# A change to a kernel

A Trainium2 kernel in raw Bass. Each change is traced through the code before it is run; then its result is given, and at the end why.

## The inputs

From the reference program:

~~~python
D_MODEL = 1024
BATCH = 1
SEQ = 256
DEPTH = 2
N_HEADS = 16
N_KV_HEADS = 4
HEAD_DIM = D_MODEL // N_HEADS
GROUP = N_HEADS // N_KV_HEADS
QKV_DIM = (N_HEADS + 2 * N_KV_HEADS) * HEAD_DIM
ROT_DIM = HEAD_DIM // 4
ROPE_THETA = 500000.0
MOBA_BLOCK = 256
MOBA_TOPK = 3
MOBA_QCHUNK = 16
SWA_WINDOW = 128
D_FF = 3584
N_EXPERTS = 8
TOP_K = 2
PLE_DIM = 256
LN_EPS = 1e-5
N_EVEN = (DEPTH + 1) // 2
N_ODD = DEPTH // 2
DN_HEADS = 4
DN_HEAD_DIM = 128
DN_WIDTH = DN_HEADS * DN_HEAD_DIM
DN_CONV = 4
DN_CHUNK = 64
SWA_HEADS = 8
SWA_HEAD_DIM = 64
SWA_WIDTH = SWA_HEADS * SWA_HEAD_DIM
DILATED_CONFIGS = ((128, 1), (512, 4), (2048, 16))
ATTN_BLOCK = 128
ROPE_DIM = SWA_HEAD_DIM // 4
D_MIX = DN_WIDTH + SWA_WIDTH
IN_SPLITS = (3 * DN_WIDTH, DN_WIDTH, DN_HEADS, DN_HEADS, SWA_WIDTH, SWA_WIDTH, SWA_WIDTH)
IN_WIDTH = sum(IN_SPLITS)
D_FF_2 = 2816
FFN_CONV = 3
NORM_EPS = 1e-6
_drawn_inputs = setup_inputs
def setup_inputs(seed=0):
    out = dict(first_inputs(seed))
    for name, value in second_inputs(seed + 1).items():
        if name != "x":
            out[name + "_2"] = value
    return out
def setup_inputs(seed=0):
    import zlib
    import numpy as np
    out = dict(_drawn_inputs(seed))
    spreads = {}
    factors = {'sinks': 5.671, 'post_ffn_norm_2': 3.32}
    for name, (base, spread) in spreads.items():
        noise = np.random.default_rng([zlib.crc32(name.encode()), seed]).standard_normal(out[name].shape)
        drawn = base * np.exp(spread * noise) if base else spread * noise
        out[name] = __import__('jax').numpy.asarray(drawn.astype(out[name].dtype))
    for name, factor in factors.items():
        out[name] = (out[name] * factor).astype(out[name].dtype)
    return out
~~~

## The kernel

This version passes the check below. Parts that the changes do not touch are left out, as marked.

~~~python
from contextlib import ExitStack
import numpy as np
import concourse.bass as bass
from concourse import mybir
F32R = mybir.dt.float32r
F32 = mybir.dt.float32
I32 = mybir.dt.int32
ALU = mybir.AluOpType
ACT = mybir.ActivationFunctionType
AXX = mybir.AxisListType.X
P = 128
S = 256
NT = S // P
DM = 1024
KC = DM // P
NHEAD = 16
DH = 64
# ... lines 18 to 22 left out
RAW = 6
# ... lines 24 to 40 left out
    def both(rule):
        return np.concatenate([rule(q0 - k0), rule(q1 - k1)], axis=1)
# ... lines 43 to 74 left out
    at, cols, n = {}, [], 0
    for name, a in parts.items():
        a = np.asarray(a, dtype=np.float32)
        at[name] = (n, a.shape[1])
# ... lines 79 to 87 left out
        self.turn, self.marked, self.seen = None, None, 0
# ... lines 89 to 94 left out
        self.events, self.turn = events, turn
    def __enter__(self):
        self.events.turn, self.events.marked = self.turn, {}
# ... lines 98 to 102 left out
        ev.turn = ev.marked = None
# ... lines 104 to 107 left out
        self.sem = events.ctx.enter_context(events.nc.semaphore(self.name)) if step else None
# ... lines 109 to 111 left out
    def mark(self, *key):
        self.n += self.step or 1
        if self.ev.marked is not None:
            self.ev.marked[self] = self.ev.marked.get(self, 0) + (self.step or 1)
            self.ev.plan.in_loop.add((self.name, key))
        self.ev.plan.value[self.name, key] = self.n
        return self.sem, self.step
    def at(self, *key):
        value = self.ev.plan.value
        v = value[self.name, key] if self.ev.plan.counted else value.get((self.name, key), 1)
        if self.counts:
            self.ev.seen = max(self.ev.seen, v + (self.ev.turn is None and (self.name, key) in self.ev.plan.in_loop)
                               * (NE - 1) * self.ev.plan.per.get(self.name, 0))
        if self.ev.turn is not None:
            return self.sem, v + self._turns()
        if (self.name, key) in self.ev.plan.in_loop:
            v += (NE - 1) * self.ev.plan.per.get(self.name, 0)
        return self.sem, v
# ... lines 130 to 143 left out
    def mark(self, *key):
        use = 1
        for before, n in self.ev.plan.opens.get(self.name, ()):
            if before < self.ev.seen:
                use = max(use, n)
        self.ev.plan.value[self.name, key] = use
        if self.ev.marked is not None:
            self.ev.plan.in_loop.add((self.name, key))
        return self.sem, 1
def build_program(nc, A, plan, debug=None):
    cst_np, cst_at = constants()
    NC = cst_np.shape[1]
    with ExitStack() as ctx:
        def sb(name, shape, dt=F32):
            return ctx.enter_context(nc.sbuf_tensor(name, shape, dt))
# ... lines 159 to 162 left out
        X = sb("X", [P, NT, DM])
        R = sb("R", [P, NT, DM])
        xT = [sb(f"xT_{part}", [P, KC, S], F32R) for part in ("hi", "lo")]
        aT = [sb(f"aT_{part}", [P, KC, S], F32R) for part in ("hi", "lo")]
# ... lines 167 to 169 left out
        msk = sb("msk", [P, 1024])
# ... lines 171 to 176 left out
        def carve(start, shapes):
# ... lines 178 to 185 left out
                out[name] = ap
                at += n
# ... lines 188 to 198 stand in the diff
        diag = R[:, 0, 0:NT * P].rearrange("p (t n) -> p t n", n=P)
        dn["vb"] = Rf[:, 0:1024].rearrange("p (a n) -> p a n", n=P)
        dn["kbg"] = Rf[:, 1024:1536].rearrange("p (a n) -> p a n", n=P)
        dn["kdec"] = Rf[:, 1536:2048].rearrange("p (a n) -> p a n", n=P)
# ... lines 203 to 218 left out
        bank = [ctx.enter_context(nc.psum_tensor(f"bank{b}", [P, 512], F32)) for b in range(8)]
# ... lines 220 to 222 left out
        ident, ones = C("ident"), C("ones")
        used = [0]
        def sm(*shape):
            n = int(np.prod(shape))
            ap = small[:, used[0]:used[0] + n]
            used[0] += n
            if len(shape) > 1:
                letters = "abcd"[:len(shape)]
                ap = ap.rearrange("p (" + " ".join(letters) + ") -> p " + " ".join(letters),
                                  **{c: s for c, s in zip(letters[1:], shape[1:])})
            return ap
        cos1, sin1 = sm(NT, 8), sm(NT, 8)
# ... lines 235 to 241 stand in the diff
        m1, m2, w1, w2 = sm(NT), sm(NT), sm(NT), sm(NT)
        memb, gates, posx = sm(NT, NE), sm(NT, NE), sm(NT, NE + 1)
        pcol, pcol2, gcol = sm(NT), sm(NT), sm(NT)
        flag_f = sm(1)
        tick = sm(9)
# ... lines 247 to 250 left out
        nsink = sm(NHEAD)
# ... lines 252 to 264 left out
            E.groups = Groups(ev, "groups", 1)
# ... lines 266 to 272 left out
        M = events("")
# ... lines 274 to 282 left out
        mask_in = ev.new("mask_loaded", 16)
# ... lines 284 to 287 left out
        probs, roped, maxed, exped = ev.new("probs"), ev.new("roped"), ev.new("maxed"), ev.new("exped")
# ... lines 289 to 293 left out
        def overflow_done():
            return V.free[3].at("ovf", "own", "sc", 1, 1)
        wo_halves = [("wo", t, nb, 2 * nb + t, (nb, t)) for nb in range(2) for t in range(NT)]
        y_halves = [("y", t, nb, 2 * t + nb, (t, nb)) for t in range(NT) for nb in range(2)]
# ... lines 298 to 304 stand in the diff
                    yield from [(("wo", L, i), "wu_out", (L - 2, i)) for i in range(4)]
                if L == 1:
                    yield (("experts",), None, None)
# ... lines 308 to 332 left out
        TURN = len(EXPERT)
        assert TURN % RAW == 0 and TURN % SPLIT == 0
        unit_at, n = {}, 0
        for key, arr, idx in stream_order():
# ... lines 337 to 344 left out
        after = expert_base + NE * TURN
# ... lines 346 to 359 left out
        def index(key, base=None):
            return unit_at[key] if base is None else base + order.index(key)
        order = [k for k, _, _ in EXPERT]
        def unit(E, pe, key, base=None):
# ... lines 364 to 372 left out
        def split_hi(E, ac, i):
            src = wait_loaded(E, ac, i)
# ... lines 375 to 384 left out
        def ahead(E, split, eng, key, base=None):
# ... lines 386 to 400 left out
        block = ctx.enter_context(nc.Block())
        @block.sync
        def _(sp):
            sp.dma_start(Rf, A["xT"].rearrange("p c n -> p (c n)")).then_inc(*first_x.mark())
            for key, arr, idx in stream_order():
                if key == ("experts",):
# ... lines 407 to 419 left out
                    with sp.Fori(0, NE) as e:
                        with ev.loop(e):
                            for j, (ekey, earr, eidx) in enumerate(EXPERT):
                                i = expert_base + j
                                sem, v = M.lo.at("unit", expert_base + (j - RAW) % TURN)
# ... lines 425 to 434 left out
                src = A[arr][idx] if len(idx) > 1 else A[arr][idx[0]]
# ... lines 436 to 440 left out
        def _(gp):
# ... lines 442 to 446 left out
            def load_vec(v):
                s = v % VSLOTS
                if v >= VSLOTS:
                    old = v - VSLOTS
                    if old >= 8:
                        gp.wait_ge(*x_ready.at(2, "mix" if old == 8 else "ffn", 1))
                    elif old % 2 == 0:
                        gp.wait_ge(*vec_used.at(old))
                    else:
                        gp.wait_ge(*x_ready.at(old // 4, "mix" if old % 4 == 1 else "ffn", 1))
                gp.dma_start(vec[:, s, :], A["vecs"][v]).then_inc(*vecs[s].mark())
            def load_mask(n):
                gp.dma_start(msk[:, :], A["masks"][n]).then_inc(*mask_in.mark())
            def load_layer(L):
                gp.wait_ge(*params.last())
# ... lines 462 to 464 left out
            gp.dma_start(cst[:, :], A["cst"]).then_inc(*consts.mark())
            load((pos_i[:, :], A["positions"], ("pos",)), (sinks, A["sinks"], ("sinks",)))
            load_mask(0)
            gp.wait_ge(*params.last())
            load((X[:, :, :], A["x"].rearrange("(t p) d -> p t d", p=P), ("X",)),
                 (alog, A["alog"], ("alog",)), (dtb, A["dtb"], ("dtb",)), (wr[:, :, :], A["wr"], ("wr",)))
# ... lines 471 to 477 stand in the diff
                gp.wait_ge(*params.last())
# ... lines 479 to 482 left out
            load_layer(2)
# ... lines 484 to 490 stand in the diff
                    load_mask(3)
                    gp.wait_ge(*x_ready.at(2, "ffn", 1))
                    load_layer(3)
            if debug:
                k = 0
                for L, w in debug["dump"]:
                    gp.wait_ge(*x_ready.at(L, w, 1))
                    gp.dma_start(A["dbg"][k].rearrange("(t p) d -> p t d", p=P), X[:, :, :]).then_inc(*stored.mark("dbg", k))
                    k += 1
        @block.tensor
        def _(pe):
            def open_bank(E, b):
                before, n = E.free[b].opened(E.groups)
                if before:
                    pe.wait_ge(E.free[b].sem, n)
                return bank[b]
            def transposes(stage, ready, scaled=False):
                for t in range(NT):
                    pe.wait_ge(*ready(t))
                    for g in range(2):
                        o = open_bank(M, 2 * t + g)
                        for c in range(4):
                            dst, src = o[:, c * P:(c + 1) * P], X[:, t, (4 * g + c) * P:(4 * g + c + 1) * P]
# ... lines 514 to 528 left out
            def part(name, L, units, n, lhs, b0, i, t):
                key = (units, L, 2 * n + i)
                u = unit(M, pe, key)
                o = open_bank(M, b0 + t) if i == 0 else bank[b0 + t]
                for kc in range(4 * i, 4 * i + 4):
                    mm = mm3(o[:, :], [a[:, kc, t * P:(t + 1) * P] for a in lhs],
                             [w[:, (kc % 4) * 512:(kc % 4 + 1) * 512] for w in u], kc == 0, kc == KC - 1)
                last = (name, L, n, t) if i else ("unit",) + key
                if i or t:
                    mm.then_inc(*M.groups.mark(*last))
                if t:
                    released(M, unit_at[key], *last)
            def linear(name, L, blocks, lhs, units=None):
                for n in range(blocks):
                    for i in range(2):
                        for t in range(NT):
                            part(name, L, units or name, n, lhs, (2 * n) % 4, i, t)
            def features(o, key_a, key_b, cols, name_a, names_b):
                for i, key in enumerate((key_a, key_b)):
                    u = unit(M, pe, key)
                    for half in range(2):
                        for m in range(2):
                            for kc in range(4 * i, 4 * i + 4):
                                c0 = (kc % 4) * 512 + cols(half, m)
                                mm = mm3(o[half][:, m * S:(m + 1) * S], [w[:, c0:c0 + P] for w in u],
                                         [a[:, kc, :] for a in xT], kc == 0 and m == 0, kc == KC - 1, lone=False)
                        if i == 1:
                            mm.then_inc(*M.groups.mark(*names_b[half]))
                    if i == 0:
                        mm.then_inc(*M.groups.mark(*name_a))
# ... lines 559 to 612 stand in the diff
                        if stage[0] < 2:
                            pe.wait_ge(*M.free[2 * t + g].at("xT", stage, t, g))
# ... lines 615 to 652 left out
                nc.tensor.matmul(o[:, 0:NE], C("before"), memb[:, 0, :], start=True, stop=True)
                nc.tensor.matmul(o[:, NE:2 * NE], ones, memb[:, 0, :], start=True, stop=False)
                nc.tensor.matmul(o[:, NE:2 * NE], C("before"), memb[:, 1, :], start=False, stop=True)
# ... lines 656 to 698 left out
                def turn(f):
                    pe.wait_ge(*E.free[5 + 2 * (f % 2)].at(tag, "h", f))
                    o = open_bank(E, 2 + f % 2)
                    for c in range(4):
                        mm = nc.tensor.transpose(o[:, c * P:(c + 1) * P], moe["h"][:, f % 2, c * P:(c + 1) * P], ident)
                    mm.then_inc(*E.groups.mark(tag, "tr", f))
# ... lines 705 to 738 left out
            def delta(L):
# ... lines 740 to 864 left out
                for t in range(NT):
# ... lines 866 to 869 left out
                    mm.then_inc(*M.groups.mark("oT", L, t))
            for L in range(2):
# ... lines 872 to 875 left out
                else:
# ... lines 877 to 888 stand in the diff
                if L == 0:
# ... lines 890 to 912 left out
                for nb in range(2):
                    for t in range(NT):
                        o = open_bank(M, 4 + 2 * nb + t)
                        for kc in range(2):
                            mm = nc.tensor.matmul(o[:, :], pT[:, kc, t * P:(t + 1) * P],
                                                  u[:, kc * DM + nb * 512:kc * DM + (nb + 1) * 512],
                                                  start=(kc == 0), stop=(kc == 1))
                        mm.then_inc(*M.groups.mark("pp", L, nb, t))
                released(M, unit_at["pp", L], "pp", L, 1, 1)
            for L in range(2, 4):
                keep_warm(WARM_PLE if L == 2 else WARM_RMS, 0 if L == 2 else 6)
# ... lines 924 to 936 stand in the diff
                dense_ffn(L)
        @block.scalar
        def _(ac):
            def wait_self(E=M):
                ac.wait_ge(*E.act.last())
            def walk(*key):
                ahead(M, split_hi, ac, key)
            def copy_T(stage, L):
                for t in range(NT):
                    for g in range(2):
                        if L < 2:
                            ac.wait_ge(*M.groups.at("tx", stage, t, g))
                            src = bank[2 * t + g][:, :].rearrange("p (c n) -> p c n", n=P)
                        else:
                            ac.wait_ge(*M.free[2 * t + g].at("xT", stage, t, g))
                            src = turned_in[:, 2 * t + g, :, :]
                        nc.scalar.copy(xT[0][:, 4 * g:4 * g + 4, t * P:(t + 1) * P], src) \
                            .then_inc(*M.act.mark("xT", stage, t, g))
            def block_out(name, L, n, b0, dst, scale=1.0):
                for t in range(NT):
# ... lines 957 to 1003 stand in the diff
            def sum_squares(L, which, src, ready):
                if M.act.n:
                    wait_self()
                for t in range(NT):
                    ac.wait_ge(*ready(t))
# ... lines 1009 to 1013 left out
            def half_squares(L, which, halves):
                wait_self()
                for name, t, nb, b, key in halves:
                    ac.wait_ge(*M.groups.at(name, L, *key))
                    nc.scalar.activation(junk[:, t, nb * 512:(nb + 1) * 512], bank[b][:, :], ACT.Square,
                                         accum_out=ss[:, t, nb:nb + 1]).then_inc(*M.act.mark("sq", L, which, nb, t))
                root(L, which, ss[:, :, 0], 1.0 / DM, C("rms_eps"))
            def dense_act(L):
                n = FFN_STEPS[L]
                for s in range(n):
# ... lines 1024 to 1037 left out
                    for half, buf in enumerate((ffn["cbg"], ffn["cbv"])):
                        ac.wait_ge(*M.groups.at("gu", L, s, half))
                        for m in range(2):
                            c = half * 22 + 2 * s + m
                            ins = nc.scalar.activation(buf[:, s % 2, m, :], bank[b + half][:, m * S:(m + 1) * S], ACT.Identity,
                                                       bias=fcw[:, c, 3:4], scale=fcw[:, c, 2:3])
# ... lines 1044 to 1060 left out
            def experts(E, tag, base):
                def walk(*key):
                    ahead(E, split_hi, ac, key, base)
# ... lines 1064 to 1077 left out
                def turned(f):
                    ac.wait_ge(*E.groups.at(tag, "tr", f))
                    if f >= 2:
                        ac.wait_ge(*E.groups.at(tag, "dn", f - 2))
                    nc.scalar.copy(hTe[0][:, f % 2, :], bank[2 + f % 2][:, :]).then_inc(*E.act.mark(tag, "hTe", f))
# ... lines 1083 to 1100 left out
            def delta(L):
# ... lines 1102 to 1158 left out
                for t in range(NT):
                    ac.wait_ge(*M.free[t].at("grow", L, t))
                    for h in range(DN_H):
                        ins = nc.scalar.activation(dn["gam"][:, t * DN_H + h, :], dn["gam"][:, t * DN_H + h, :], ACT.Exp,
                                                   bias=ngc[:, t, h:h + 1])
# ... lines 1164 to 1188 left out
                nc.scalar.activation(rn8, ss, ACT.Sqrt, bias=C("rms_eps"), scale=1.0 / P).then_inc(*M.act.mark("ort", L))
                block_out("in", L, 6, 2, att["qn"][:, :, 1024:1536])
                for t in range(NT):
                    ac.wait_ge(*M.groups.at("oT", L, t))
                    nc.scalar.copy(aT[0][:, 0:4, t * P:(t + 1) * P], bank[t][:, :].rearrange("p (c n) -> p c n", n=P)) \
                        .then_inc(*M.act.mark("oT", L, t))
            M.ev.seen = V.ev.seen = 0
            ac.wait_ge(*first_x.at())
            nc.scalar.copy(xT[0][:, :, :], Rf.rearrange("p (c n) -> p c n", n=S)).then_inc(*M.act.mark("xT", "first"))
# ... lines 1198 to 1201 left out
            nc.scalar.activation(sin1, red, ACT.Sin).then_inc(*angles_done.mark("sin"))
            ac.wait_ge(*angles.at("cos"))
            nc.scalar.activation(cos1, ang, ACT.Sin).then_inc(*angles_done.mark("cos"))
            ac.wait_ge(*params.at("sinks"))
# ... lines 1206 to 1214 stand in the diff
                copy_T((L, "mix"), L)
                if L == 0:
                    dense_act(0)
                else:
                    ac.wait_ge(*params.at("wr"))
                    nc.scalar.copy(wr_s[0][:, :, :], wr[:, :, :]).then_inc(*M.act.mark("wr"))
                    ac.wait_ge(*decided.at("m"))
                    nc.scalar.activation(w2, w2, ACT.Exp).then_inc(*M.act.mark("w2"))
# ... lines 1223 to 1237 left out
                for nb in range(2):
                    walk("pg", L, 2 * nb)
                    for t in range(NT):
                        b = (2 * nb + t) % 4
                        ac.wait_ge(*M.groups.at("pg", L, nb, t))
                        nc.scalar.activation(att["sg"][:, 2 * nb + t, :], bank[b][:, :], ACT.Sigmoid).then_inc(*M.free[b].mark("pg", L, nb, t))
                    walk("pg", L, 2 * nb + 1)
            for L in range(2, 4):
                sum_squares(L, "in", X, lambda t: x_ready.at(*((1, "ple", t) if L == 2 else (2, "ffn", t))))
                copy_T((L, "in"), L)
# ... lines 1248 to 1255 stand in the diff
                walk("wo", L, 3)
                sum_squares(L, "pre", X, lambda t: x_ready.at(L, "mix", t))
# ... lines 1258 to 1262 left out
        def _(ve):
# ... lines 1264 to 1268 left out
            def chain(ins, E=M, *key):
                step(ins, E, *key)
                sync(E)
            def walk(*key):
                ahead(M, split_lo, ve, key)
            def rest_T(stage, L):
                for t in range(NT):
                    for g in range(2):
                        ve.wait_ge(*M.groups.at("tx", stage, t, g))
                        ve.wait_ge(*M.act.at("xT", stage, t, g))
                        cols = slice(t * P, (t + 1) * P)
                        hi = xT[0][:, 4 * g:4 * g + 4, cols].bitcast(F32)
                        dst = xT[1][:, 4 * g:4 * g + 4, cols]
                        if L < 2:
                            V_.tensor_tensor(dst, bank[2 * t + g][:, :].rearrange("p (c n) -> p c n", n=P), hi, ALU.subtract) \
                                .then_inc(*M.free[2 * t + g].mark("xT", stage, t, g))
# ... lines 1285 to 1287 left out
            def vec_row(v):
                s = v % VSLOTS
                ve.wait_ge(vecs[s].sem, 16 * (v // VSLOTS + 1))
                return vec[:, s, :]
            def rope(L, blocks, h0, h1, cos, sin):
                n_h = h1 - h0
                for t in range(NT):
                    for name, n, b in blocks:
                        ve.wait_ge(*M.free[b + t].at(name, L, n, t))
                    q = (att["qn"] if L < 2 else qk2)[:, t, h0 * DH:h1 * DH].rearrange("p (h d) -> p h d", d=DH)
                    x1, x2 = q[:, :, 0:8], q[:, :, 8:16]
                    c = cos[:, t, :].unsqueeze(1).to_broadcast([P, n_h, 8])
                    s = sin[:, t, :].unsqueeze(1).to_broadcast([P, n_h, 8])
                    tm = [att["tmp"][:, i, 0:n_h, :] for i in range(4)]
                    step(V_.tensor_tensor(tm[0], x1, c, ALU.mult))
                    step(V_.tensor_tensor(tm[1], x2, s, ALU.mult))
                    step(V_.tensor_tensor(tm[2], x2, c, ALU.mult))
# ... lines 1305 to 1353 stand in the diff
                        take(t, nb)
                        step(V_.bn_stats(st6[:, t, nb, :], R[:, t, nb * 512:(nb + 1) * 512]))
# ... lines 1356 to 1510 left out
                        V_.tensor_tensor(r, r, bank[2 * t + nb][:, :], ALU.add).then_inc(*E.free[2 * t + nb].mark(tag, which, "sc", t, nb))
# ... lines 1512 to 1515 left out
                def walk(*key):
                    ahead(E, split_lo, ve, key, base)
# ... lines 1518 to 1749 left out
            chain(V_.tensor_tensor(ang, ang, rnd, ALU.subtract))
            V_.tensor_scalar(ang, ang, PI, -PI, ALU.min, ALU.max).then_inc(*angles.mark("cos"))
            ve.wait_ge(*params.at("sinks"))
            chain(V_.tensor_scalar(nsink, sinks, -1.0, None, ALU.mult))
            ve.wait_ge(*angles_done.at("cos"))
# ... lines 1755 to 1766 stand in the diff
                                            bank[b][:, :], ALU.mult, ALU.add).then_inc(*M.free[b].mark(name, L, nb, t))
                    ve.wait_ge(*M.free[b].at(name, L, nb, t))
                def take_wo(t, nb):
                    if t == 0:
                        walk("wo", L, 2 * nb)
# ... lines 1772 to 1781 left out
                if L == 1:
                    ve.wait_ge(*M.act.at("wr"))
                    V_.tensor_tensor(wr_s[1][:, :, :], wr[:, :, :], wr_s[0][:, :, :].bitcast(F32), ALU.subtract).then_inc(*wsmall.mark("wr"))
# ... lines 1785 to 1826 left out
            for L in range(2, 4):
                pre_norm(L, "in", "in")
                if L == 3:
# ... lines 1830 to 1836 stand in the diff
                pre_norm(L, "mix", "pre")
                walk("wo", L, 3)
# ... lines 1839 to 1841 left out
def layout(a):
# ... lines 1843 to 1850 left out
    def paired(g, u):
        lead, n = g.shape[:-2], g.shape[-1] // 256
        k = len(lead)
        both = np.stack([w.reshape(lead + (2, 4, P, n, 256)) for w in (g, u)], axis=-2)
        both = both.transpose(tuple(range(k)) + (k + 3, k, k + 2, k + 1, k + 4, k + 5))
# ... lines 1856 to 1876 left out
    for L in range(2):
        rowsv += [np32("ln_mix_g")[L], np32("ln_mix_b")[L], np32("ln_ffn_g")[L], np32("ln_ffn_b")[L]]
    for L in range(2):
# ... lines 1880 to 1887 left out
    for name, src in (("wu_eg", "w_exp_gate"), ("wu_eu", "w_exp_up")):
# ... lines 1889 to 1924 left out
~~~

## The check

Each version is built for the chip and then run in the instruction-level simulator with its race detector on. The run must end, and the outputs must be finite and agree with the reference within bounds. A version can fail by a data race, a semaphore race, a deadlock, NaN or inf, wrong values, a read of memory that it has not written, or a refusal by the build. The simulator fills memory that was never written with NaN and refuses most reads of bytes that still belong to an earlier tile.

## Change 1, to the kernel above

~~~diff
--- before.py
+++ after.py
@@ -188,11 +188,10 @@
             assert at <= ARENA, at
             return out
         att = carve(0, [("qn", (NT, 1536)), ("kd", (NT, 4, 2, DH)), ("qT", (8, S)), ("kT", (4, S)),
-                        ("pt", (2, 384)), ("tmp", (4, 20, 8))])
+                        ("pt", (2, 384)), ("tmp", (4, 20, 8)), ("pr", (2, 2, 384))])
         qk2 = vec
-        for name, t in (("s", 0), ("pr", 1)):
-            att[name] = att["qn"][:, t, 0:768].rearrange("p (i n) -> p i n", i=2)
         Rf = R[:, :, :].rearrange("p t d -> p (t d)")
+        att["s"] = Rf[:, 0:1536].rearrange("p (i e n) -> p i e n", i=2, e=2)
         att["sg"] = Rf.rearrange("p (a n) -> p a n", n=512)
         dn = carve(0, [("cv", (12, S)), ("z", (NT, 512)), ("gB", (N_DN, P)), ("bB", (N_DN, P)),
                        ("gam", (N_DN, P)), ("kb", (DN_H, S)), ("DT", (N_DN, P)), ("Xl", (N_DN, P))])
@@ -235,7 +234,7 @@
         ang, red, rnd = sm(NT, 8), sm(NT, 8), sm(NT, 8)
         pos_f = sm(NT)
         sinks = sm(NHEAD)
-        nmax, rsum, esink, rden = sm(2, 2), sm(2, 2), sm(2, 2), sm(2, 2)
+        nmax, rsum, esink, rden = sm(2, 2, 2), sm(2, 2, 2), sm(2, 2, 2), sm(2, 2, 2)
         st6, mv, sd, rstd = sm(NT, 2, 6), sm(NT, 2), sm(NT), sm(NT)
         ss = sm(NT, DN_H)
         lg, lg2, oh1, oh2, sc8 = sm(NT, NE), sm(NT, NE), sm(NT, NE), sm(NT, NE), sm(NT, NE)
@@ -298,7 +297,7 @@
         def stream_order():
             for L in range(4):
                 if L < 2:
-                    yield from [(("qkv", L, i), "wu_qkv", (L, i)) for i in range(6)]
+                    yield from [(("qkv", L, i), "wu_qkv", (L, i)) for i in (4, 5, 0, 1, 2, 3)]
                     yield from [(("wo", L, i), "wu_o", (L, i)) for i in range(4)]
                 else:
                     yield from [(("in", L, i), "wu_in", (L - 2, i)) for i in range(14)]
@@ -471,7 +470,7 @@
             load_vec(0)
             load_vec(1)
             for L in range(2):
-                gp.wait_ge(*maxed.at(L, NHEAD - 1))
+                gp.wait_ge(*M.free[1].at("sc", L, 15))
                 load_mask(1 if L == 0 else 3)
                 load_vec(4 * L + 2)
                 load_vec(4 * L + 3)
@@ -484,7 +483,7 @@
             for L in (2, 3):
                 gp.wait_ge(*inverse.at(L, LEVELS - 1, "LT", 1))
                 load_mask(2)
-                gp.wait_ge(*maxed.at(L, 7))
+                gp.wait_ge(*M.free[1].at("sc", L, 7))
                 load_vec(2 * L + 4)
                 load_vec(2 * L + 5)
                 if L == 2:
@@ -559,54 +558,108 @@
                         released(M, unit_at[key], *name_a)
                     else:
                         released(M, unit_at[key], *names_b[1])
-            def attention(L, heads, kchunk, out0):
-                def scores(h):
-                    j, lo = h // 2, DH * (h % 2)
-                    o = open_bank(M, 4 + h % 2)
-                    q = att["qT"][lo:lo + DH, j, :]
-                    k = att["kT"][lo:lo + DH, kchunk(h), :]
-                    nc.tensor.matmul(o[:, 0:P], q[:, 0:P], k[:, 0:P], start=True, stop=True)
-                    nc.tensor.matmul(o[:, P:3 * P], q[:, P:S], k[:, :], start=True, stop=True) \
-                        .then_inc(*M.groups.mark("sc", L, h))
-                def turn(h):
-                    pe.wait_ge(*probs.at(L, h))
-                    o = open_bank(M, 6 + h % 2)
+            def scores(L, p, kc):
+                b = 4 * (1 - p % 2)
+                o = [open_bank(M, b + e) for e in range(2)]
+                for t in range(NT):
+                    for e in range(2):
+                        q = att["qT"][DH * e:DH * (e + 1), p, t * P:(t + 1) * P]
+                        k = att["kT"][DH * e:DH * (e + 1), kc, 0:(t + 1) * P]
+                        mm = nc.tensor.matmul(o[e][:, t * P:(2 * t + 1) * P], q, k, start=True, stop=True)
+                        if t == 1:
+                            mm.then_inc(*M.groups.mark("sc", L, 2 * p + e))
+            def turn_probs(L, p):
+                pe.wait_ge(*probs.at(L, p))
+                for e in range(2):
+                    o = open_bank(M, 6 + e)
                     for c in range(3):
-                        mm = nc.tensor.transpose(o[:, c * P:(c + 1) * P], att["pr"][:, h % 2, c * P:(c + 1) * P], ident)
-                    mm.then_inc(*M.groups.mark("pt", L, h))
-                def values(h):
-                    j, lo = h // 2, DH * (h % 2)
-                    o = bank[2 + j % 2] if h % 2 else open_bank(M, 2 + j % 2)
-                    pe.wait_ge(*M.free[6 + h % 2].at("pt", L, h))
-                    vcol = 1280 + DH * (h // 4) if L < 2 else 1024 + DH * h
-                    nc.tensor.matmul(o[lo:lo + DH, 0:S], att["qn"][:, 0, vcol:vcol + DH], att["pt"][:, h % 2, 0:S],
+                        mm = nc.tensor.transpose(o[:, c * P:(c + 1) * P], att["pr"][:, p % 2, e, c * P:(c + 1) * P], ident)
+                    mm.then_inc(*M.groups.mark("pt", L, 2 * p + e))
+            def values(L, p):
+                o = open_bank(M, 2 + p % 2)
+                vcol = [1280 + DH * (p // 2)] * 2 if L < 2 else [1024 + DH * (2 * p + e) for e in range(2)]
+                for e in range(2):
+                    pe.wait_ge(*M.free[6 + e].at("pt", L, 2 * p + e))
+                    nc.tensor.matmul(o[DH * e:DH * (e + 1), 0:S], att["qn"][:, 0, vcol[e]:vcol[e] + DH], att["pt"][:, e, 0:S],
                                      start=True, stop=False)
-                    nc.tensor.matmul(o[lo:lo + DH, P:S], att["qn"][:, 1, vcol:vcol + DH], att["pt"][:, h % 2, S:S + P],
-                                     start=False, stop=True).then_inc(*M.groups.mark("pv", L, h))
-                for i in range(heads + 3):
-                    if i < heads:
-                        scores(i)
-                    if 2 <= i < heads + 2:
-                        turn(i - 2)
+                    mm = nc.tensor.matmul(o[DH * e:DH * (e + 1), P:S], att["qn"][:, 1, vcol[e]:vcol[e] + DH], att["pt"][:, e, S:S + P],
+                                          start=False, stop=True)
+                mm.then_inc(*M.groups.mark("pv", L, p))
+            def turn_heads(L, key, srcs, ready, banks):
+                for t in range(NT):
+                    pe.wait_ge(*ready(t))
+                    o = open_bank(M, banks + t)
+                    for c in range(4):
+                        mm = nc.tensor.transpose(o[:, c * P:(c + 1) * P], srcs(t, c), ident)
+                    mm.then_inc(*M.groups.mark("qkT", L, t, key))
+            def turned_heads(L, key, banks):
+                for t in range(NT):
+                    pe.wait_ge(*M.free[banks + t].at("qkT", L, t, key))
+            def out_ready(L, pairs):
+                for p in pairs:
+                    pe.wait_ge(*M.free[2 + p % 2].at("pv", L, p))
+            def mixer(L):
+                def keys(t, c):
+                    return att["kd"][:, t, c, :, :].rearrange("p a b -> p (a b)")
+                def queries(g):
+                    return lambda t, c: att["qn"][:, t, (4 * g + c) * P:(4 * g + c + 1) * P]
+                def block(n, b0, halves=(0, 1)):
+                    for i in halves:
+                        for t in range(NT):
+                            part("qkv", L, "qkv", n, xT, b0, i, t)
+                block(2, 0)
+                block(0, 2)
+                turn_heads(L, "k", keys, lambda t: roped.at(L, t, NHEAD), 6)
+                block(1, 0, (0,))
+                turn_heads(L, 0, queries(0), lambda t: roped.at(L, t, 0), 6)
+                turned_heads(L, "k", 6)
+                turned_heads(L, 0, 6)
+                scores(L, 0, 0)
+                scores(L, 1, 0)
+                block(1, 0, (1,))
+                for i in range(2, 11):
+                    if i == 4:
+                        turn_heads(L, 1, queries(1), lambda t: roped.at(L, t, 8), 6)
+                        turned_heads(L, 1, 6)
+                    if i < 8:
+                        scores(L, i, i // 2)
+                    if i < 10:
+                        turn_probs(L, i - 2)
                     if i >= 3:
-                        values(i - 3)
-            def turn_qk(L, nq):
-                for t in range(NT):
-                    pe.wait_ge(*roped.at(L, t, NHEAD if L < 2 else 0))
-                    for g in range(nq // 4 + 1):
-                        o = open_bank(M, (3 * t + g) % 4)
-                        for c in range(4):
-                            if L >= 2:
-                                src = qk2[:, t, (4 * g + c) * P:(4 * g + c + 1) * P]
-                            elif g < nq // 4:
-                                src = att["qn"][:, t, (4 * g + c) * P:(4 * g + c + 1) * P]
-                            else:
-                                src = att["kd"][:, t, c, :, :].rearrange("p a b -> p (a b)")
-                            mm = nc.tensor.transpose(o[:, c * P:(c + 1) * P], src, ident)
-                        mm.then_inc(*M.groups.mark("qkT", L, t, g))
-                for t in range(NT):
-                    for g in range(nq // 4 + 1):
-                        pe.wait_ge(*M.free[(3 * t + g) % 4].at("qkT", L, t, g))
+                        values(L, i - 3)
+                    if i >= 8 and i < 10:
+                        if i == 8:
+                            out_ready(L, range(4))
+                        part("wo", L, "wo", 0, aT, 0, 0, i - 8)
+                out_ready(L, range(4, 8))
+                out_projection(L)
+            def out_projection(L):
+                for t in range(NT):
+                    part("wo", L, "wo", 0, aT, 0, 1, t)
+                for i in range(2):
+                    for t in range(NT):
+                        part("wo", L, "wo", 1, aT, 2, i, t)
+            def local_attention(L):
+                def both(t, c):
+                    return qk2[:, t, c * P:(c + 1) * P]
+                turn_heads(L, 0, both, lambda t: roped.at(L, t, 0), 0)
+                turn_heads(L, "k", lambda t, c: both(t, 4 + c), lambda t: roped.at(L, t, 0), 2)
+                turned_heads(L, 0, 0)
+                turned_heads(L, "k", 2)
+                for i in range(7):
+                    if i < 4:
+                        scores(L, i, i)
+                    if 2 <= i < 6:
+                        turn_probs(L, i - 2)
+                    if i >= 3:
+                        values(L, i - 3)
+                    if i >= 4 and i < 6:
+                        if i == 4:
+                            for t in range(NT):
+                                pe.wait_ge(*M.free[t].at("oT", L, t))
+                        part("wo", L, "wo", 0, aT, 0, 0, i - 4)
+                out_ready(L, range(4))
+                out_projection(L)
             def xT_ready(stage):
                 for t in range(NT):
                     for g in range(2):
@@ -877,12 +930,7 @@
                     keep_warm(WARM_PLE, 0)
                     transposes((L, "in"), lambda t: x_ready.at(0, "ple", t))
                     xT_ready((L, "in"))
-                linear("qkv", L, 3, xT)
-                turn_qk(L, 8)
-                attention(L, NHEAD, lambda h: h // 4, 0)
-                for j in range(8):
-                    pe.wait_ge(*M.free[2 + j % 2].at("pv", L, j))
-                linear("wo", L, 2, aT)
+                mixer(L)
                 keep_warm(WARM_LN, 6)
                 transposes((L, "mix"), lambda t: x_ready.at(L, "mix", t))
                 xT_ready((L, "mix"))
@@ -924,13 +972,7 @@
                 transposes((L, "in"), lambda t: prenorm.at(L, "in", t), True)
                 xT_ready((L, "in"))
                 delta(L)
-                turn_qk(L, 4)
-                attention(L, 8, lambda h: h // 2, 4)
-                for t in range(NT):
-                    pe.wait_ge(*M.free[t].at("oT", L, t))
-                for j in range(4):
-                    pe.wait_ge(*M.free[2 + j % 2].at("pv", L, j))
-                linear("wo", L, 2, aT)
+                local_attention(L)
                 keep_warm(WARM_RMS, 6)
                 transposes((L, "mix"), lambda t: prenorm.at(L, "mix", t), True)
                 xT_ready((L, "mix"))
@@ -957,47 +999,71 @@
                     ac.wait_ge(*M.groups.at(name, L, n, t))
                     nc.scalar.activation(dst[:, t, :], bank[b0 + t][:, :], ACT.Copy, scale=scale) \
                         .then_inc(*M.free[b0 + t].mark(name, L, n, t))
-            def qkv_out(L):
-                for n in range(3):
-                    walk("qkv", L, 2 * n)
-                    block_out("qkv", L, n, (2 * n) % 4, att["qn"][:, :, n * 512:(n + 1) * 512], DH ** -0.5 if n < 2 else 1.0)
-                    walk("qkv", L, 2 * n + 1)
-            def copy_qkT(L, nq):
-                for t in range(NT):
-                    for g in range(nq // 4 + 1):
-                        b = (3 * t + g) % 4
-                        ac.wait_ge(*M.groups.at("qkT", L, t, g))
-                        dst = att["qT"][:, 4 * g:4 * g + 4, t * P:(t + 1) * P] if g < nq // 4 \
-                            else att["kT"][:, :, t * P:(t + 1) * P]
-                        nc.scalar.copy(dst, bank[b][:, :].rearrange("p (c n) -> p c n", n=P)) \
-                            .then_inc(*M.free[b].mark("qkT", L, t, g))
-            def attention(L, heads, out0):
-                def exps(h):
-                    i = h % 2
-                    ac.wait_ge(*maxed.at(L, h))
-                    if h >= 2:
-                        ac.wait_ge(*M.groups.at("pt", L, h - 2))
+            def copy_heads(L, key, banks, dst):
+                for t in range(NT):
+                    ac.wait_ge(*M.groups.at("qkT", L, t, key))
+                    nc.scalar.copy(dst[:, :, t * P:(t + 1) * P], bank[banks + t][:, :].rearrange("p (c n) -> p c n", n=P)) \
+                        .then_inc(*M.free[banks + t].mark("qkT", L, t, key))
+            def exps(L, p):
+                i = p % 2
+                for e in range(2):
+                    ac.wait_ge(*M.free[4 * (1 - i) + e].at("sc", L, 2 * p + e))
+                if L == 1:
+                    ac.wait_ge(*maxed.at(p))
+                if p >= 2:
+                    ac.wait_ge(*M.groups.at("pt", L, 2 * (p - 2) + 1))
+                for e in range(2):
                     for q, (a, b) in enumerate(((0, P), (P, 3 * P))):
-                        ins = nc.scalar.activation(att["pr"][:, i, a:b], att["s"][:, i, a:b], ACT.Exp,
-                                                   bias=nmax[:, i, q:q + 1], accum_out=rsum[:, i, q:q + 1])
-                    if L == 1:
-                        ins = nc.scalar.activation(esink[:, i, :], nmax[:, i, :], ACT.Exp, bias=sinks[:, h:h + 1])
-                    ins.then_inc(*exped.mark(L, h))
-                def turned(h):
-                    ac.wait_ge(*M.groups.at("pt", L, h))
-                    if h >= 2:
-                        ac.wait_ge(*M.groups.at("pv", L, h - 2))
-                    nc.scalar.copy(att["pt"][:, h % 2, :], bank[6 + h % 2][:, 0:384]).then_inc(*M.free[6 + h % 2].mark("pt", L, h))
-                def out(j):
-                    ac.wait_ge(*M.groups.at("pv", L, 2 * j + 1))
-                    nc.scalar.copy(aT[0][:, out0 + j, :], bank[2 + j % 2][:, 0:S]).then_inc(*M.act.mark("aT", L, j))
-                for i in range(heads + 3):
-                    if i < heads:
-                        exps(i)
-                    if 2 <= i < heads + 2:
-                        turned(i - 2)
-                    if i >= 4 and i % 2 == 0:
-                        out(i // 2 - 2)
+                        ins = nc.scalar.activation(att["pr"][:, i, e, a:b], att["s"][:, i, e, a:b], ACT.Exp,
+                                                   bias=nmax[:, i, e, q:q + 1], scale=-1.0, accum_out=rsum[:, i, e, q:q + 1])
+                if L == 1:
+                    ins = nc.scalar.activation(esink[:, i, :, :], esink[:, i, :, :], ACT.Exp)
+                ins.then_inc(*exped.mark(L, p))
+            def turned(L, p):
+                for e in range(2):
+                    ac.wait_ge(*M.groups.at("pt", L, 2 * p + e))
+                    if p and e == 0:
+                        ac.wait_ge(*M.groups.at("pv", L, p - 1))
+                    nc.scalar.copy(att["pt"][:, e, :], bank[6 + e][:, 0:384]).then_inc(*M.free[6 + e].mark("pt", L, 2 * p + e))
+            def heads_out(L, p, out0):
+                ac.wait_ge(*M.groups.at("pv", L, p))
+                nc.scalar.copy(aT[0][:, out0 + p, :], bank[2 + p % 2][:, 0:S]).then_inc(*M.act.mark("aT", L, p))
+            def mixer(L):
+                def block(n, b0):
+                    block_out("qkv", L, n, b0, att["qn"][:, :, n * 512:(n + 1) * 512], DH ** -0.5 if n < 2 else 1.0)
+                walk("qkv", L, 4)
+                block(2, 0)
+                walk("qkv", L, 5)
+                walk("qkv", L, 0)
+                block(0, 2)
+                walk("qkv", L, 1)
+                copy_heads(L, "k", 6, att["kT"])
+                walk("qkv", L, 2)
+                copy_heads(L, 0, 6, att["qT"][:, 0:4, :])
+                exps(L, 0)
+                exps(L, 1)
+                block(1, 0)
+                for i in range(2, 12):
+                    if i == 4:
+                        copy_heads(L, 1, 6, att["qT"][:, 4:8, :])
+                    if i < 8:
+                        exps(L, i)
+                    if i == 2:
+                        walk("qkv", L, 3)
+                    if i < 10:
+                        turned(L, i - 2)
+                    if i >= 4:
+                        heads_out(L, i - 4, 0)
+            def local_attention(L):
+                copy_heads(L, 0, 0, att["qT"][:, 0:4, :])
+                copy_heads(L, "k", 2, att["kT"])
+                for i in range(8):
+                    if i < 4:
+                        exps(L, i)
+                    if 2 <= i < 6:
+                        turned(L, i - 2)
+                    if i >= 4:
+                        heads_out(L, i - 4, 4)
             def root(L, which, src, scale, eps):
                 ac.wait_ge(*stats.at(L, which))
                 nc.scalar.activation(sd, src, ACT.Sqrt, bias=eps, scale=scale).then_inc(*rooted.mark(L, which))
@@ -1206,9 +1272,7 @@
             for L in range(2):
                 if L:
                     copy_T((L, "in"), L)
-                qkv_out(L)
-                copy_qkT(L, 8)
-                attention(L, NHEAD, 0)
+                mixer(L)
                 for i in range(4):
                     walk("wo", L, i)
                 root(L, "mix", mv[:, :, 1], 1.0, C("ln_eps"))
@@ -1248,8 +1312,7 @@
                 delta(L)
                 walk("in", L, 12)
                 walk("in", L, 13)
-                copy_qkT(L, 4)
-                attention(L, 8, 4)
+                local_attention(L)
                 for i in range(3):
                     walk("wo", L, i)
                 half_squares(L, "mix", wo_halves)
@@ -1305,49 +1368,76 @@
                     chain(V_.tensor_tensor(tm[3], x1, s, ALU.mult))
                     step(V_.tensor_tensor(x1, tm[0], tm[1], ALU.subtract))
                     last = V_.tensor_tensor(x2, tm[2], tm[3], ALU.add)
-                    if L < 2 and h0:
+                    if h0 == NHEAD:
                         chain(last)
                         k = att["qn"][:, t, 1024:1280].rearrange("p (h d) -> p h d", d=DH)
                         V_.tensor_copy(att["kd"][:, t, :, 0, :], k)
                         last = V_.tensor_copy(att["kd"][:, t, :, 1, :], k)
                     last.then_inc(*roped.mark(L, t, h0))
                     ve.wait_ge(*roped.at(L, t, h0))
-            def attention(L, heads, out0):
-                ve.wait_ge(mask_in.sem, 16 * (L + 1 if L < 2 else 2 * L))
-                def scores(h):
-                    i, b = h % 2, 4 + h % 2
-                    ve.wait_ge(*M.groups.at("sc", L, h))
-                    if h >= 2:
-                        ve.wait_ge(*exped.at(L, h - 2))
-                    V_.tensor_tensor(att["s"][:, i, :], bank[b][:, 0:384], msk[:, 0:384], ALU.add).then_inc(*M.free[b].mark("sc", L, h))
-                    ve.wait_ge(*M.free[b].at("sc", L, h))
+            def scores(L, p):
+                i, b = p % 2, 4 * (1 - p % 2)
+                if p == 0:
+                    ve.wait_ge(mask_in.sem, 16 * (L + 1 if L < 2 else 2 * L))
+                if p >= 2:
+                    ve.wait_ge(*exped.at(L, p - 2))
+                for e in range(2):
+                    ve.wait_ge(*M.groups.at("sc", L, 2 * p + e))
                     for q, (a, c) in enumerate(((0, P), (P, 3 * P))):
-                        ins = V_.tensor_reduce(nmax[:, i, q:q + 1], att["s"][:, i, a:c], AXX, ALU.max, negate=True)
-                    if L == 1:
-                        chain(ins)
-                        ins = V_.tensor_scalar(nmax[:, i, :], nmax[:, i, :], nsink[:, h:h + 1], None, ALU.min)
-                    ins.then_inc(*maxed.mark(L, h))
-                def normalise(h):
-                    i = h % 2
-                    ve.wait_ge(*exped.at(L, h))
-                    if L == 1:
-                        chain(V_.tensor_tensor(rsum[:, i, :], rsum[:, i, :], esink[:, i, :], ALU.add))
-                    chain(V_.reciprocal(rden[:, i, :], rsum[:, i, :]))
-                    for q, (a, c) in enumerate(((0, P), (P, 3 * P))):
-                        ins = V_.tensor_scalar(att["pr"][:, i, a:c], att["pr"][:, i, a:c], rden[:, i, q:q + 1], None, ALU.mult)
-                    ins.then_inc(*probs.mark(L, h))
-                def rest(j):
-                    ve.wait_ge(*M.groups.at("pv", L, 2 * j + 1))
-                    ve.wait_ge(*M.act.at("aT", L, j))
-                    V_.tensor_tensor(aT[1][:, out0 + j, :], bank[2 + j % 2][:, 0:S], aT[0][:, out0 + j, :].bitcast(F32), ALU.subtract) \
-                        .then_inc(*M.free[2 + j % 2].mark("pv", L, j))
-                for i in range(heads + 3):
-                    if i < heads:
-                        scores(i)
-                    if 1 <= i <= heads:
-                        normalise(i - 1)
-                    if i >= 4 and i % 2 == 0:
-                        rest(i // 2 - 2)
+                        ins = V_.tensor_tensor_reduce(att["s"][:, i, e, a:c], bank[b + e][:, a:c], msk[:, a:c], -1.0, 3.0e38,
+                                                      ALU.add, ALU.min, accum_out=nmax[:, i, e, q:q + 1])
+                    ins.then_inc(*M.free[b + e].mark("sc", L, 2 * p + e))
+                if L == 1:
+                    two = [P, 2, 2]
+                    for e in range(2):
+                        ve.wait_ge(*M.free[b + e].at("sc", L, 2 * p + e))
+                    chain(V_.tensor_tensor(nmax[:, i, :, :], nmax[:, i, :, :], nsink[:, 2 * p:2 * p + 2].unsqueeze(2).to_broadcast(two), ALU.min))
+                    ins = V_.tensor_tensor(esink[:, i, :, :], nmax[:, i, :, :], sinks[:, 2 * p:2 * p + 2].unsqueeze(2).to_broadcast(two), ALU.add)
+                    ins.then_inc(*maxed.mark(p))
+            def normalise(L, p):
+                i = p % 2
+                ve.wait_ge(*exped.at(L, p))
+                if L == 1:
+                    chain(V_.tensor_tensor(rsum[:, i, :, :], rsum[:, i, :, :], esink[:, i, :, :], ALU.add))
+                chain(V_.reciprocal(rden[:, i, :, :], rsum[:, i, :, :]))
+                for q, (a, c) in enumerate(((0, P), (P, 3 * P))):
+                    pr = att["pr"][:, i, :, a:c]
+                    ins = V_.tensor_tensor(pr, pr, rden[:, i, :, q:q + 1].to_broadcast([P, 2, c - a]), ALU.mult)
+                ins.then_inc(*probs.mark(L, p))
+            def heads_rest(L, p, out0):
+                ve.wait_ge(*M.groups.at("pv", L, p))
+                ve.wait_ge(*M.act.at("aT", L, p))
+                V_.tensor_tensor(aT[1][:, out0 + p, :], bank[2 + p % 2][:, 0:S], aT[0][:, out0 + p, :].bitcast(F32), ALU.subtract) \
+                    .then_inc(*M.free[2 + p % 2].mark("pv", L, p))
+            def mixer(L):
+                walk("qkv", L, 4)
+                rope(L, (("qkv", 2, 0),), NHEAD, NHEAD + 4, cos1, sin1)
+                walk("qkv", L, 5)
+                walk("qkv", L, 0)
+                rope(L, (("qkv", 0, 2),), 0, 8, cos1, sin1)
+                walk("qkv", L, 1)
+                scores(L, 0)
+                scores(L, 1)
+                walk("qkv", L, 2)
+                normalise(L, 0)
+                rope(L, (("qkv", 1, 0),), 8, 16, cos1, sin1)
+                for i in range(2, 12):
+                    if i < 8:
+                        scores(L, i)
+                    if i == 2:
+                        walk("qkv", L, 3)
+                    if i < 9:
+                        normalise(L, i - 1)
+                    if i >= 4:
+                        heads_rest(L, i - 4, 0)
+            def local_attention(L):
+                for i in range(8):
+                    if i < 4:
+                        scores(L, i)
+                    if 1 <= i < 5:
+                        normalise(L, i - 1)
+                    if i >= 4:
+                        heads_rest(L, i - 4, 4)
             def layer_norm(L, which, v, take):
                 for nb in range(2):
                     for t in range(NT):
@@ -1755,12 +1845,7 @@
             for L in range(2):
                 if L:
                     rest_T((L, "in"), L)
-                for i in range(5):
-                    walk("qkv", L, i)
-                rope(L, (("qkv", 0, 0), ("qkv", 1, 2)), 0, NHEAD, cos1, sin1)
-                walk("qkv", L, 5)
-                rope(L, (("qkv", 2, 0),), NHEAD, NHEAD + 4, cos1, sin1)
-                attention(L, NHEAD, 0)
+                mixer(L)
                 def take(t, nb, name, b):
                     ve.wait_ge(*M.groups.at(name, L, *((nb, t) if name == "wo" else (t, nb))))
                     V_.scalar_tensor_tensor(R[:, t, nb * 512:(nb + 1) * 512], X[:, t, nb * 512:(nb + 1) * 512], ALPHA,
@@ -1830,7 +1915,7 @@
                     walk("dn", 2, FFN_STEPS[2] - 1)
                 delta(L)
                 walk("in", L, 13)
-                attention(L, 8, 4)
+                local_attention(L)
                 for i in range(3):
                     walk("wo", L, i)
                 post_norm(L, "mix", 4 + 2 * L, wo_halves)
~~~

### Trace

1. The hunks in order.
   - Arena: `pr` gets its own `(2, 2, 384)` in the arena; `s` moves to `Rf[:, 0:1536]`.
   - Small tiles: `nmax`, `rsum`, `esink`, `rden` grow from 4 to 8 columns each.
   - Stream: qkv order becomes 4, 5, 0, 1, 2, 3.
   - Gpsimd: mask loads wait on `M.free[1]` "sc" head 15, or head 7 for layers 2 and 3.
   - Tensor: `scores` (banks `4 * (1 - p % 2)` + e), `turn_probs` (6, 7), `values` (2, 3), `turn_heads`, `mixer`, `local_attention`; two call sites.
   - Scalar: `copy_heads`, `exps`, `turned`, `heads_out`, `mixer`, `local_attention`; call sites.
   - Vector: fused mask-add and minimum, `normalise`, `heads_rest`, `mixer`, `local_attention`; call sites.

2. Arena. Per partition in elements: qn 3072, kd 1024, qT 2048, kT 1024, pt 768, tmp 640 give 8576, and pr 1536 gives 10112. For `dn`, cv 3072 and z 1024, plus six more areas; with the code's index `t * DN_H + h` and four heads N_DN is 8, so each of the six is 1024 and the sum is 10240. That passes the same `assert at <= ARENA`, so 10112 does too. `pr` now covers DT and Xl. Does Scalar overwrite them early? `exps` waits for `M.free` "sc", which Vector marks after its own `delta`, on a group that Tensor marks after its `delta`. Closed by that wait.

3. `s` in R. It overlays vb and kbg in layers 2 and 3, and the initial xT image in layer 0. Vector writes it only after `M.groups.at("sc", ...)`; matmuls complete in program order, as the Trainium skill states for TensorE, so earlier reads of vb and kbg are finished. The first-image copy on Scalar precedes the xT that those matmuls use. Closed. The small tiles grow by 16 columns, and the capacity of `small` is in left-out lines.

4. Softmax arithmetic. `s` = -(score + mask), and the minimum is -max. Then `exp(-1.0 * s + nmax)` is exp(score - max). For L = 1, `nmax` is lowered to -max(max, sink) and `esink` = nmax + sinks before Exp. The signs agree. The Vector instruction has one PSUM input, `bank[b + e]`, and one SBUF input, which the Trainium skill allows. Finite and legal.

5. Mask release. Head 15 is p = 7, e = 1, bank 4 * (1 - 1) + 1 = 1. Head 7 is p = 3, e = 1, bank 1 again. Both names are marked by Vector under `M.free[b + e].mark("sc", L, 2 * p + e)`, so the waits have producers.

6. Bank plan of Tensor's `mixer`, first trips, L = 0.
   - `block(2, 0)`: banks 0, 1, drained by Scalar's `block(2, 0)`.
   - `block(0, 2)`: banks 2, 3, drained by Scalar's `block(0, 2)`.
   - `turn_heads(L, "k", ..., 6)`: banks 6, 7.
   - `block(1, 0, (0,))`: `part` with i = 0 runs `open_bank(M, b0 + t)` for banks 0 and 1 and accumulates kc 0 to 3. No group completes the accumulation here: `stop` is `kc == KC - 1`, that is kc 7, which belongs to i = 1.
   - `turn_heads(L, 0, ..., 6)`: banks 6, 7 after "k" is copied.
   - `scores(L, 0, 0)`: b = 4 * (1 - 0) = 4, banks 4, 5.
   - `scores(L, 1, 0)`: b = 4 * (1 - 1) = 0, banks 0, 1.
   - `block(1, 0, (1,))`: kc 4 to 7 into banks 0, 1, without opening them.

   Can pair 1 open bank 0 while block 1 is half accumulated there?

7. Who releases bank 0 for block 1. `open_bank` runs `pe.wait_ge(E.free[b].sem, n)` whenever the bank has an earlier use. The body of `opened` is in left-out lines; from its use it waits for the release of the prior use. The only release for block 1 is Scalar's `block_out("qkv", L, 1, 0, ...)`, which first does `ac.wait_ge(*M.groups.at(name, L, n, t))` with name "qkv", n = 1. That group is `last = (name, L, n, t) if i else ("unit",) + key`, so it is marked only at i = 1, in `block(1, 0, (1,))`, after `scores(L, 1, 0)` on the same queue. Tensor therefore waits for a release that depends on its own later instruction.

8. Does another engine break the ring? Scalar runs `exps(L, 0)`, `exps(L, 1)`, `block(1, 0)`. `exps(L, 1)` waits for `M.free[0]` "sc" head 2, which Vector marks only after `M.groups.at("sc", L, 2)`, which Tensor marks at the end of `scores(L, 1, 0)`. Vector runs `scores(L, 0)`, `scores(L, 1)`, then later `rope(... ("qkv", 1, 0) ...)`, so it also stops at pair 1. All three stand still: Tensor at opening bank 0, Vector at "sc" head 2, Scalar at its release. The unit waits do not help, since the qkv units 2 and 3 come after.

9. Could the threshold be met by another increment on `free[0]`? The earlier use of bank 0 is block 2, released once by Scalar, and that satisfies the opening by block 1. Marks take a use number from `ev.plan.opens`, one per opening, so pair 1's opening needs one more. If the threshold did not count block 1, the `start=True` matmuls of pair 1 would overwrite columns 0 to 383 of the partial sum. The printed protocol points to the wait.

10. Remaining places. Later pairs alternate 4, 5 and 0, 1 with Vector draining them. `part("wo", L, "wo", 0, aT, 0, 0, i - 8)` opens bank 0 at i = 8, after pair 7. In `local_attention`, banks 0 to 3 are used by the transposes and drained before `scores(L, 1, 1)`, and no accumulation is open across the calls of `scores`. `turned` waits for "pv" of p - 1 before rewriting `pt`. `values` writes the two heads into partition halves, different quadrants of one bank. Those places hold.

11. Weighing. The cycle at the second score pair of layer 0 holds on every schedule, because it follows from the queues' program orders. The remaining doubt is the hidden body of `opened`, which would only exchange the stop for another failure. The forecast is that the run stops, with Tensor held at bank 0.

Verdict before the run: it deadlocks (chance of passing: 5 in 100).

### Result

The version deadlocked.

~~~text
DeadlockException: Deadlock detected!
simulate(): machine quiescent with 17 timeline(s) still parked — deadlock:
  core 0 I-1101: parked on SemWait { wait: SyncWait { sync_type: semaphore, id: 101, ant_name: Some("free0"), wait_mode: sem_ge_imm, wait_value: Some(2), wait_reg: None }, receive_overhead_ns: 12 }
  core 0 I-11094: parked on SemWait { wait: SyncWait { sync_type: semaphore, id: 101, ant_name: Some("free0"), wait_mode: sem_ge_imm, wait_value: Some(3), wait_reg: None }, receive_overhead_ns: 4 }
  core 0 I-13417: parked on SemWait { wait: SyncWait { sync_type: semaphore, id: 100, ant_name: Some("groups"), wait_mode: sem_ge_imm, wait_value: Some(14), wait_reg: None }, receive_overhead_ns: 7 }
[cut]
~~~

## Trying a fix

Step 7 found it. The cut message names no engine, but free0 >= 2 fits Tensor opening bank 0 for pair 1, free0 >= 3 Scalar's `exps(L, 1)`, and groups >= 14 Vector's wait for "sc" head 2. The half-done block needs banks that pair 1 leaves alone: 2 and 3.

~~~diff
--- before.py
+++ after.py
@@ -611,5 +611,5 @@
                 block(0, 2)
                 turn_heads(L, "k", keys, lambda t: roped.at(L, t, NHEAD), 6)
-                block(1, 0, (0,))
+                block(1, 2, (0,))
                 turn_heads(L, 0, queries(0), lambda t: roped.at(L, t, 0), 6)
                 turned_heads(L, "k", 6)
@@ -617,5 +617,5 @@
                 scores(L, 0, 0)
                 scores(L, 1, 0)
-                block(1, 0, (1,))
+                block(1, 2, (1,))
                 for i in range(2, 11):
                     if i == 4:
@@ -1043,5 +1043,5 @@
                 exps(L, 0)
                 exps(L, 1)
-                block(1, 0)
+                block(1, 2)
                 for i in range(2, 12):
                     if i == 4:
@@ -1421,5 +1421,5 @@
                 walk("qkv", L, 2)
                 normalise(L, 0)
-                rope(L, (("qkv", 1, 0),), 8, 16, cos1, sin1)
+                rope(L, (("qkv", 1, 2),), 8, 16, cos1, sin1)
                 for i in range(2, 12):
                     if i < 8:
~~~

Banks 2 and 3 are released after block 0 and next opened by `values` at i = 3, after block 1 has finished. Pair 1 then waits only for block 2's release, so the ring is open. Tensor, Scalar and Vector name the new banks alike. No space is added. The remaining risks are the left-out unit walk and the new fused reduction, whose results no run has yet compared with the reference. Chance of passing: 80 in 100.

The patched version passed the check.

The check passed, which confirms that the queues end and the outputs agree; the patched version was not run on a chip. The patch cures the fault and keeps the split block. Block 1 now waits for Scalar's release of block 0, no longer block 2's. The forecast has banks 2 and 3 "next opened by `values`" after block 0; block 1 opens them first. No hunk was tested alone.

## Why change 1 failed

The rule comes from the code: a bank reopens only after its previous opening is released, and a "qkv" block is released only after its second half. Before the change `linear` finished both halves before any scores, and those used banks 4 and 5. A chip would hang too: the waits are real, and the Trainium skill lets TensorE reorder only LDWEIGHTS, not matmuls (not run).

The trace in hindsight. The forecast before the first run was right. Steps 6 to 8 decided it. At least three statements are false. Step 8 has "Scalar at its release": Scalar stands in `exps(L, 1)`, at free0 >= 3, and has not yet reached `block(1, 0)`, where the release is. The cycle is the same. Step 8 again: "the qkv units 2 and 3 come after". With key `2 * n + i`, unit 2 is read by `block(1, 0, (0,))`, before `scores(L, 1, 0)`; of the two, Tensor reads unit 3 alone afterwards. The cycle does not depend on it. Step 1 says that mask loads wait on "head 7 for layers 2 and 3": `load_mask(2)` stands before that wait, and `load_mask(3)` follows it only under `if L == 2`, so in layer 3 the wait holds back only the two `load_vec` calls. This does not touch the cycle either.

Steps 7 and 9 rested on the left-out body of `opened`. The stop itself bears out the wait, so the overwrite alternative of step 9 did not occur. Step 2 inferred N_DN = 8, and step 3 left the capacity of `small` open; the build got past both. The patched version also passed the comparison with the reference, which agrees with the softmax arithmetic of step 4.

To carry over. When a change splits an accumulation and puts other work between its halves, list the banks that work opens on the same queue. If one is the accumulation's own bank, its release waits on an instruction behind that opening.
